# A change to a kernel

A Trainium2 kernel in Tile. Each change is traced through the code before it is run; then its result is given, and at the end why.

## The inputs

From the reference program:

~~~python
D_MODEL = 1024
BATCH = 1
SEQ = 256
DEPTH = 2
GRID_W = 64
CTX_LEN = 256
MIX_WIDTH = 2 * D_MODEL
SSD_WIDTH = D_MODEL
SSD_HEAD_DIM = 64
SSD_HEADS = SSD_WIDTH // SSD_HEAD_DIM
SSD_GROUPS = 2
SSD_HPG = SSD_HEADS // SSD_GROUPS
SSD_STATE = 128
SSD_CHUNK = 128
CONV_K = 3
CONV_CH = SSD_WIDTH + 2 * SSD_GROUPS * SSD_STATE
GLA_HEADS = 4
GLA_V_WIDTH = MIX_WIDTH - SSD_WIDTH
GLA_K_WIDTH = GLA_V_WIDTH // 2
GLA_DK = GLA_K_WIDTH // GLA_HEADS
GLA_DV = GLA_V_WIDTH // GLA_HEADS
GLA_GATE_RANK = 16
GLA_GATE_NORM = 16.0
GLA_CHUNK = 64
D_FF = 4 * D_MODEL
EPS = 1e-6
IN_COLS = (2 * SSD_WIDTH + 2 * SSD_GROUPS * SSD_STATE + 2 * SSD_HEADS
           + 2 * GLA_K_WIDTH + 2 * GLA_V_WIDTH + 2 * GLA_GATE_RANK)
kernel_name = 'hybrid_ssd_gla_prefix_dit_block'
_drawn_inputs = setup_inputs
def setup_inputs(seed: int = 0) -> dict:
    key = jax.random.key(seed)
    ks = jax.random.split(key, 24)
    D = D_MODEL
    f32 = jnp.float32
    def nrm(k, shape, scale):
        return jax.random.normal(k, shape, f32) * scale
    dt0 = jnp.exp(jax.random.uniform(ks[10], (DEPTH, 2, SSD_HEADS), f32)
                  * (math.log(0.1) - math.log(0.001)) + math.log(0.001))
    return {
        'x': nrm(ks[0], (BATCH, SEQ, D), 1.0),
        'c': nrm(ks[1], (BATCH, D), 1.0),
        'ctx': nrm(ks[2], (BATCH, CTX_LEN, D), 1.0),
        'c_ctx': nrm(ks[3], (D,), 1.0),
        'w_ada': nrm(ks[4], (DEPTH, D, 6 * D), 0.5 * D ** -0.5),
        'b_ada': nrm(ks[5], (DEPTH, 6 * D), 0.02),
        'norm1_g': 1.0 + nrm(ks[6], (DEPTH, D), 0.02),
        'w_in': nrm(ks[7], (DEPTH, D, IN_COLS), D ** -0.5),
        'conv_w': nrm(ks[8], (DEPTH, CONV_K, CONV_K, CONV_CH), 1.0 / CONV_K),
        'conv_b': nrm(ks[9], (DEPTH, CONV_CH), 0.02),
        'dt_bias': dt0 + jnp.log(-jnp.expm1(-dt0)),
        'a_log': jnp.log(jax.random.uniform(ks[11], (DEPTH, 2, SSD_HEADS), f32, minval=1.0, maxval=16.0)),
        'd_skip': 1.0 + nrm(ks[12], (DEPTH, 2, SSD_HEADS), 0.02),
        'ssd_norm_g': 1.0 + nrm(ks[13], (DEPTH, SSD_WIDTH), 0.02),
        'gla_w2': nrm(ks[14], (DEPTH, 2, GLA_GATE_RANK, GLA_K_WIDTH), GLA_GATE_RANK ** -0.5),
        'gla_b2': nrm(ks[15], (DEPTH, 2, GLA_K_WIDTH), 0.02),
        'gla_norm_g': 1.0 + nrm(ks[16], (DEPTH, GLA_DV), 0.02),
        'w_out': nrm(ks[17], (DEPTH, MIX_WIDTH, D), MIX_WIDTH ** -0.5),
        'norm2_g': 1.0 + nrm(ks[18], (DEPTH, D), 0.02),
        'w_ff1': nrm(ks[19], (DEPTH, D, D_FF), D ** -0.5),
        'w_ff2': nrm(ks[20], (DEPTH, D_FF, D), D_FF ** -0.5),
        'final_norm_g': 1.0 + nrm(ks[21], (D,), 0.02),
    }
def setup_inputs(seed=0):
    import zlib
    import numpy as np
    out = dict(_drawn_inputs(seed))
    spreads = {}
    factors = {'norm1_g': 4.978,
     'conv_b': 26.261,
     'd_skip': 200.0,
     'ssd_norm_g': 52.018,
     'gla_b2': 8.0,
     'gla_norm_g': 26.95,
     'norm2_g': 12.348,
     'final_norm_g': 20.732}
    for name, (base, spread) in spreads.items():
        noise = np.random.default_rng([zlib.crc32(name.encode()), seed]).standard_normal(out[name].shape)
        drawn = base * np.exp(spread * noise) if base else spread * noise
        out[name] = __import__('jax').numpy.asarray(drawn.astype(out[name].dtype))
    for name, factor in factors.items():
        out[name] = (out[name] * factor).astype(out[name].dtype)
    return out
~~~

## The kernel

This version passes the check below. Parts that the changes do not touch are left out, as marked.

~~~python
from contextlib import ExitStack
import concourse.bass as bass
import concourse.tile as tile
from concourse import mybir
from concourse.masks import make_identity
from concourse._compat import with_exitstack
F32 = mybir.dt.float32
BF16 = mybir.dt.bfloat16
F32R = mybir.dt.float32r
I32 = mybir.dt.int32
AF = mybir.ActivationFunctionType
ALU = mybir.AluOpType
PSUM = bass.MemoryType.PSUM
P = 128
D = 1024
KD = D // P
T = 512
EPS = 1e-6
C_Z, C_X, C_B, C_C, C_DT, C_Q, C_K, C_V, C_R, C_GA = (
    0, 1024, 2048, 2304, 2560, 2592, 3104, 3616, 4640, 5664)
@with_exitstack
def hybrid_kernel(ctx, tc, x, c, ctx_in, c_ctx, w_ada, b_ada, norm1_g, w_in, conv_w, conv_b,
# ... lines 23 to 25 left out
    V, S, G, PE = nc.vector, nc.scalar, nc.gpsimd, nc.tensor
    cp = ctx.enter_context(tc.tile_pool(name="cp", bufs=1))
    wp = ctx.enter_context(tc.tile_pool(name="wp", bufs=3))
    acc = ctx.enter_context(tc.tile_pool(name="acc", bufs=4, space=PSUM))
    spp = ctx.enter_context(tc.tile_pool(name="spp", bufs=4, space=PSUM))
    AHEAD = 700
    uid = [0]
    pool = [None]
    def nm(s):
        uid[0] += 1
        return f"{s}{uid[0]}"
    def spt():
        return spp.tile([P, 512], F32, tag="sp", name=nm("sp"))
    def act_(o, i, f, **kw):
        return S.activation(o, i, f, **kw)
    ident = cp.tile([P, P], F32, name="ident")
    make_identity(nc, ident)
    ones = cp.tile([P, 1], F32, name="ones")
    V.memset(ones, 1.0)
    mle_i = cp.tile([P, P], I32, name="mle_i")
    mge_i = cp.tile([P, P], I32, name="mge_i")
    mle = cp.tile([P, P], F32, name="mle")
    mge = cp.tile([P, P], F32, name="mge")
    for t_, sgn in ((mle_i, 1), (mle, 1), (mge_i, -1), (mge, -1)):
        G.memset(t_, 1)
        G.affine_select(t_, t_, pattern=[[sgn, P]], compare_op=ALU.is_ge, fill=0.0, base=0,
                        channel_multiplier=-sgn)
    m128 = cp.tile([P, 513], BF16, name="m128")
    m64 = cp.tile([P, 513], BF16, name="m64")
    for t_, s_ in ((m128, 128), (m64, 64)):
        V.memset(t_, 1.0)
        V.memset(t_[:, 0:513:s_], 0.0)
    sel = cp.tile([P, 48], F32R, name="sel")
    V.tensor_tensor(sel, ident[:, 0:48], ident[:, 64:112], op=ALU.add)
    comb = cp.tile([P, 2], F32, name="comb")
# ... lines 61 to 63 left out
    hT = cp.tile([P, KD, T], F32, name="hT")
    mods = [cp.tile([P, 48, 2], F32, name=f"mod{l}") for l in range(2)]
    gc1 = [cp.tile([P, KD, 2], F32, name=f"gc1_{l}") for l in range(2)]
    gc2 = [cp.tile([P, KD, 2], F32, name=f"gc2_{l}") for l in range(2)]
    cs = cp.tile([P, KD, 32], F32, name="cs")
    dtb = [cp.tile([48, 1], F32, name=f"dtb{l}") for l in range(2)]
    acol = [cp.tile([48, 1], F32, name=f"acol{l}") for l in range(2)]
    dsk = [cp.tile([P, 16], F32, name=f"dsk{l}") for l in range(2)]
    pA = cp.tile([P, P], F32, name="pA")
    pB = [cp.tile([P, 108], F32, name=f"pB{l}") for l in range(2)]
    pD = cp.tile([P, 84], F32, name="pD")
    with tc.tile_pool(name="st", bufs=1) as st:
        rD = st.tile([84, P], F32, name="rD")
# ... lines 77 to 85 left out
        for i in range(4):
            xt = st.tile([P, D], F32, name=f"xr{i}")
# ... lines 88 to 90 left out
        rA = st.tile([P, P], F32, name="rA")
# ... lines 92 to 94 left out
        rB = [st.tile([108, P], F32, name=f"rB{l}") for l in range(2)]
        for l in range(2):
            ld(rB[l], conv_w[l].rearrange("a b (f p) -> (a b f) p", p=P))
        dr = st.tile([P, 2, 2, 16], F32, name="dr")
        ld(dr, d_skip.unsqueeze(0).to_broadcast([P, 2, 2, 16]))
        for l in range(2):
# ... lines 101 to 107 left out
            V.tensor_scalar_mul(acol[l], acol[l], -1.0)
        def cols(dst, rows, n):
            ps = spt()
            PE.transpose(ps[:, 0:n], rows[0:n], ident[0:n, 0:n])
            V.tensor_copy(dst, ps[:, 0:n])
# ... lines 113 to 124 left out
    def bada(l, f):
        return pA[:, l * 48 + f:l * 48 + f + 1]
    cb_col = lambda l, f: pD[:, 16 + l * 12 + f:17 + l * 12 + f]
    sn_col = lambda l, f: pD[:, 40 + l * 8 + f:41 + l * 8 + f]
    b2_col = lambda l, d, h: pD[:, 56 + (l * 2 + d) * 4 + h:57 + (l * 2 + d) * 4 + h]
    fin_col = lambda f: pD[:, 72 + f:73 + f]
    gn_col = lambda l, f: pD[:, 80 + l * 2 + f:81 + l * 2 + f]
    cw_col = lambda l, ky, kx, f: pB[l][:, (ky * 3 + kx) * 12 + f:(ky * 3 + kx) * 12 + f + 1]
    def wraw(src, nk, ncol):
        raw = wp.tile([P, nk, ncol], F32, tag="wraw", name=nm("wr"))
        nc.sync.dma_start(raw, src.rearrange("(k p) c -> p k c", p=P))
        return raw
    def wsplit(raw, nk, ncol):
        hi = wp.tile([P, nk, ncol], F32R, tag="whi", name=nm("wh"))
        lo = wp.tile([P, nk, ncol], F32R, tag="wlo", name=nm("wl"))
        act_(hi, raw, AF.Copy)
        V.tensor_tensor(lo, raw, hi.bitcast(F32), op=ALU.subtract)
        return hi, lo
    def wblock(src, nk, ncol):
        with tc.high_priority(offset=AHEAD):
            return wsplit(wraw(src, nk, ncol), nk, ncol)
    def mm3(ps, a, b, start, stop):
        PE.matmul(ps, lhsT=a[0], rhs=b[0], start=start, stop=False)
        PE.matmul(ps, lhsT=a[0], rhs=b[1], start=False, stop=False)
        PE.matmul(ps, lhsT=a[1], rhs=b[0], start=False, stop=stop)
    def ada(l, blocks, rb=1):
        for b in blocks:
            ps = spt()
            for half in range(8 // rb):
                raw = pool[0].tile([P, rb, 512], F32, tag="t" if rb == 1 else "wada", name=nm("wa"))
                nc.sync.dma_start(raw, w_ada[l, half * rb * P:(half + 1) * rb * P, b * 512:b * 512 + 512]
                                  .rearrange("(k p) c -> p k c", p=P))
                for kk in range(rb):
                    k = half * rb + kk
                    j = k % 4
                    PE.matmul(ps[32 * j:32 * j + 32, :], lhsT=cs[:, k, :], rhs=raw[:, kk, :],
                              start=k < 4, stop=k >= 4, tile_position=(0, 32 * j))
            part = pool[0].tile([P, 512], F32, tag="t", name=nm("ada"))
            act_(part, ps, AF.Copy)
            p2 = spt()
            for i in range(4):
                PE.matmul(p2[:, 2 * i:2 * i + 2], lhsT=part[:, i * P:(i + 1) * P], rhs=comb,
                          start=True, stop=True)
            V.tensor_tensor(mods[l][:, b * 4:b * 4 + 4, :],
                            p2[:, 0:8].rearrange("p (a b) -> p a b", b=2),
                            pA[:, l * 48 + b * 4:l * 48 + b * 4 + 4].unsqueeze(2).to_broadcast([P, 4, 2]),
                            op=ALU.add)
    def gains(l, which):
        gc = (gc1, gc2)[which][l]
        s0 = 8 + 24 * which
        g0 = 96 + 16 * which + 8 * l
        V.scalar_tensor_tensor(gc, mods[l][:, s0:s0 + 8, :], 1.0,
                               pA[:, g0:g0 + 8].unsqueeze(2).to_broadcast([P, KD, 2]),
                               op0=ALU.add, op1=ALU.mult)
        return gc
    def rsqrt(src, n, mean, eps=EPS):
        v = cp.tile([P, n], F32, tag=f"rsv{n}", name=nm("rsv"), bufs=3)
        y = cp.tile([P, n], F32, tag=f"rsy{n}", name=nm("rsy"), bufs=3)
        t_ = cp.tile([P, n], F32, tag=f"rst{n}", name=nm("rst"), bufs=3)
        V.tensor_scalar(v, src, mean, eps, op0=ALU.mult, op1=ALU.add)
        act_(t_, v, AF.Ln)
        act_(y, t_, AF.Exp, scale=-0.5)
        V.tensor_tensor(t_, y, y, op=ALU.mult)
        V.tensor_tensor(t_, t_, v, op=ALU.mult)
        V.tensor_scalar(t_, t_, -0.5, 1.5, op0=ALU.mult, op1=ALU.add)
        V.tensor_tensor(y, y, t_, op=ALU.mult)
        return y
    def rms_stats(t0):
        n = (T - t0) // P
        ss = spt()
        for f in range(KD):
            sq = pool[0].tile([P, T], F32, tag="t", name=nm("sq"))
            act_(sq[:, t0:T], hT[:, f, t0:T], AF.Square)
            for i in range(n):
                PE.matmul(ss[:, i:i + 1], lhsT=sq[:, t0 + i * P:t0 + (i + 1) * P], rhs=ones,
                          start=f == 0 and i == 0, stop=f == KD - 1 and i == n - 1)
        return rsqrt(ss[:, 0:n], n, 1.0 / D)
    def segs(t0):
        return [(0, 256, 1), (256, 512, 0)] if t0 == 0 else [(256, 512, 0)]
    def norm_u(l, which, t0):
        y = rms_stats(t0)
        n = (T - t0) // P
        gc = gains(l, which)
        bc = spt()
        for i in range(n):
            PE.matmul(bc[:, t0 + i * P:t0 + (i + 1) * P], lhsT=y[:, i:i + 1].to_broadcast([P, P]),
                      rhs=ident, start=True, stop=True)
        u = []
        for f in range(KD):
            uh = pool[0].tile([P, T], F32R, tag="t", name=nm("uh"))
            ul = pool[0].tile([P, T], F32R, tag="t", name=nm("ul"))
            t_ = pool[0].tile([P, T], F32, tag="t", name=nm("nt"))
            V.tensor_tensor(t_[:, t0:T], hT[:, f, t0:T], bc[:, t0:T], op=ALU.mult)
            for a, b, v in segs(t0):
                V.tensor_scalar(t_[:, a:b], t_[:, a:b], gc[:, f, v:v + 1],
                                mods[l][:, 24 * which + f, v:v + 1], op0=ALU.mult, op1=ALU.add)
            act_(uh[:, t0:T], t_[:, t0:T], AF.Copy)
            V.tensor_tensor(ul[:, t0:T], t_[:, t0:T], uh[:, t0:T].bitcast(F32), op=ALU.subtract)
            u.append((uh, ul))
        return u
    def usl(u, k, a, b):
        return (u[k][0][:, a:b], u[k][1][:, a:b])
    def wsl(w, k, a, b):
        return (w[0][:, k, a:b], w[1][:, k, a:b])
    def proj_fm(w, u, c0, n, t0, evac, nk=KD):
        ncol = 256 if n % 256 == 0 else 128
        bk = 1024 // ncol
        for b in range(n // ncol):
            cc = c0 + b * ncol
            ws = [wblock(w[i * bk * P:(i + 1) * bk * P, cc:cc + ncol], bk, ncol) for i in range(nk // bk)]
            for f in range(ncol // P):
                ps = acc.tile([P, T], F32, tag="acc", name=nm("acc"))
                for k in range(nk):
                    mm3(ps[:, t0:T], wsl(ws[k // bk], k % bk, f * P, (f + 1) * P), usl(u, k, t0, T),
                        k == 0, k == nk - 1)
                with tc.high_priority(offset=AHEAD):
                    evac(b * (ncol // P) + f, ps)
    def proj_fk(w, u, c0, t0, evac, f0=0):
        pss = [acc.tile([P, T], F32, tag="acc", name=nm("acc")) for _ in range(4)]
        for b in range(4):
            wb = wblock(w[b * 2 * P:(b + 1) * 2 * P, c0:c0 + 512], 2, 512)
            for kk in range(2):
                k = b * 2 + kk
                for f in range(4):
                    mm3(pss[f][:, t0:T], wsl(wb, kk, f * P, (f + 1) * P), usl(u, k, t0, T), k == 0, k == KD - 1)
        for f in range(4):
            with tc.high_priority(offset=AHEAD):
                evac(f0 + f, pss[f])
    def proj_tm(w, u, c0, t0, evac):
        tl = list(range(t0 // P, 4))
        pss = {i: acc.tile([P, T], F32, tag="acc", name=nm("acc")) for i in tl}
        for b in range(4):
            wb = wblock(w[b * 2 * P:(b + 1) * 2 * P, c0:c0 + 512], 2, 512)
            for i in tl:
                for kk in range(2):
                    k = b * 2 + kk
                    mm3(pss[i], usl(u, k, i * P, (i + 1) * P), wsl(wb, kk, 0, 512), k == 0, k == KD - 1)
        for i in tl:
            with tc.high_priority(offset=AHEAD):
                evac(i, pss[i])
    def small(l, u):
        wv = w_in[l].rearrange("(k p) c -> p k c", p=P)
        w2 = mp.tile([112, 512], F32, tag="w2", name=nm("w2"), bufs=1)
        ps = acc.tile([P, T], F32, tag="acc", name=nm("acc"))
        for b in range(2):
            raw = wp.tile([P, 4, 112], F32, tag="wraw", name=nm("wr"))
# ... lines 271 to 281 left out
        ga = mp.tile([112, T], F32, tag="ga", name=nm("ga"), bufs=1)
        act_(ga[64:112], ps[64:112], AF.Copy)
        sA = mp.tile([112, T], F32, tag="t", name=nm("sA"))
        sB = mp.tile([112, T], F32, tag="t", name=nm("sB"))
        t1 = mp.tile([48, T], F32, tag="t", name=nm("t1"))
        t2 = mp.tile([48, T], F32, tag="t", name=nm("t2"))
        ahl = mp.tile([112, T], F32R, tag="ahl", name=nm("ahl"), bufs=1)
# ... lines 289 to 292 left out
        act_(t2, t2, AF.Exp, scale=-1.0)
        act_(t2, t2, AF.Ln, bias=1.0)
        V.scalar_tensor_tensor(t1, t1, 0.0, t2, op0=ALU.max, op1=ALU.add)
# ... lines 296 to 311 left out
        for s_ in (sA, sB):
# ... lines 313 to 315 left out
            tm = mp.tile([P, 4, 112], F32, tag=f"tm{len(tms)}", name=nm("tm"), bufs=1)
            act_(tm, pt[:, 0:448].rearrange("p (i r) -> p i r", r=112), AF.Copy)
            tms.append(tm)
        naf = mp.tile([P, 4, 16], F32, tag="naf", name=nm("naf"), bufs=1)
        V.tensor_scalar_mul(naf, tms[0][:, :, 0:16], -1.0)
        decs = []
        for d in range(2):
            pd = spt()
            row = P - 1 if d == 0 else 0
            for i in range(4):
                PE.matmul(pd[:, i * 16:i * 16 + 16], lhsT=ident[:, row:row + 1].to_broadcast([P, P]),
                          rhs=tms[1][:, i, 32 * d:32 * d + 16], start=True, stop=True)
            dec = mp.tile([P, 4, 16], F32, tag=f"dec{d}", name=nm("dec"), bufs=1)
            V.tensor_copy(dec, pd[:, 0:64].rearrange("p (i r) -> p i r", r=16))
            decs.append(dec)
        return dict(ga=ga, w2=w2, ahl=ahl, tm1=tms[0], naf=naf, tm2=tms[1], dec=decs)
    def mt(n="t"):
        return mp.tile([P, T], F32, tag="t", name=nm(n))
    def conv(l, f, ps, t0, dst):
        a = mt("cv")
        act_(a[:, t0:T], ps[:, t0:T], AF.Identity, bias=cb_col(l, f), scale=cw_col(l, 1, 1, f))
        if t0 == 0:
            for kx, o0, i0 in ((0, 1, 0), (2, 0, 1)):
                V.scalar_tensor_tensor(a[:, o0:o0 + 255], ps[:, i0:i0 + 255], cw_col(l, 1, kx, f),
                                       a[:, o0:o0 + 255], op0=ALU.mult, op1=ALU.add)
        a3 = a[:, 256:512].rearrange("p (y x) -> p y x", x=64)
        p3 = ps[:, 256:512].rearrange("p (y x) -> p y x", x=64)
        for ky in range(3):
            for kx in range(3):
                if ky == 1 and kx == 1:
                    continue
                y0, y1 = max(0, 1 - ky), min(4, 5 - ky)
                x0, x1 = max(0, 1 - kx), min(64, 65 - kx)
                V.scalar_tensor_tensor(a3[:, y0:y1, x0:x1],
                                       p3[:, y0 + ky - 1:y1 + ky - 1, x0 + kx - 1:x1 + kx - 1],
                                       cw_col(l, ky, kx, f), a3[:, y0:y1, x0:x1],
                                       op0=ALU.mult, op1=ALU.add)
        act_(dst[:, t0:T], a[:, t0:T], AF.Silu)
    def bcast(ap, n):
        return ap.unsqueeze(2).to_broadcast([ap.shape[0], ap.shape[1], n])
    def to_tok(src, dst):
        ps = spt()
        for i in range(4):
            PE.transpose(ps[:, i * P:(i + 1) * P], src[:, i * P:(i + 1) * P], ident)
        act_(dst, ps.rearrange("p (i c) -> p i c", c=P), AF.Copy)
    def to_heads(slabs, tl, gcol):
        t0 = tl[0] * P
        ps = spt()
        for i in tl:
            PE.transpose(ps[:, i * P:(i + 1) * P], slabs(i), ident)
        hh = mp.tile([P, T], F32R, tag="t", name=nm("hh"))
        hl = mp.tile([P, T], F32R, tag="t", name=nm("hl"))
        act_(hh[:, t0:T], ps[:, t0:T], AF.Copy, scale=gcol)
        V.scalar_tensor_tensor(hl[:, t0:T], ps[:, t0:T], gcol, hh[:, t0:T].bitcast(F32),
                               op0=ALU.mult, op1=ALU.subtract)
        return hh, hl
    def ssd_in(l, g, u, t0, after=None):
        r = {}
        xt = mp.tile([P, 4, 512], F32, tag="A", bufs=NA, name=nm("xt"))
        r["x"] = xt
        def evX(f, ps):
            sx = mt("sx")
            conv(l, g * 4 + f, ps, 0, sx)
            to_tok(sx, xt[:, :, f * P:(f + 1) * P])
        if after is not None:
            proj_fk(w_in[l], u, C_X + g * 512, 0, evX)
            r["sm"] = after()
        else:
            proj_fm(w_in[l], u, C_X + g * 512, 512, 0, evX)
        r["B"] = mt("BT")
        r["C"] = mt("CT")
        bt = mt("Bt").rearrange("p (i c) -> p i c", c=P)
        r["Bt"] = bt
        def evB(f, ps):
            conv(l, 8 + g, ps, 0, r["B"])
            to_tok(r["B"], bt)
        proj_fm(w_in[l], u, C_B + g * P, P, 0, evB)
        proj_fm(w_in[l], u, C_C + g * P, P, t0, lambda f, ps: conv(l, 10 + g, ps, t0, r["C"]))
        zt = mp.tile([P, 4, 512], F32, tag="A", bufs=NA, name=nm("zt"))
        r["z"] = zt
        proj_tm(w_in[l], u, C_Z + g * 512, t0, lambda i, ps: act_(zt[:, i, :], ps, AF.Silu))
        return r
    def ssd_scan(l, g, r, sm, t0):
        tl = list(range(t0 // P, 4))
        n = len(tl)
        BT, CT, Bt, xt, zt = r["B"], r["C"], r["Bt"], r["x"], r["z"]
        tm1, tm2, dec, ahl, naf = sm["tm1"], sm["tm2"], sm["dec"], sm["ahl"], sm["naf"]
        x4 = xt.rearrange("p i (h q) -> p i h q", q=64)
        y = mp.tile([P, 4, 512], F32, tag="A", bufs=NA, name=nm("y"))
        H = {}
        for d, order in ((0, (0, 1, 2, 3)), (1, (1, 0, 3, 2))):
            prev = None
            hst = mp.tile([P, 3, 512], F32, tag="A", bufs=NA, name=nm("H"))
            for idx, i in enumerate(order):
                H[d, i] = prev
                if idx == 3:
                    break
                xw = mt("xw")
                V.tensor_tensor(xw.rearrange("p (h q) -> p h q", q=64), x4[:, i],
                                bcast(tm2[:, i, 64 + 32 * d + 8 * g:72 + 32 * d + 8 * g], 64), op=ALU.mult)
                ps = spt()
                PE.matmul(ps, lhsT=Bt[:, i, :], rhs=xw, start=True, stop=True)
                nh = hst[:, idx]
                if prev is None:
                    act_(nh, ps, AF.Copy)
                else:
                    V.tensor_tensor(nh.rearrange("p (h q) -> p h q", q=64),
                                    prev.rearrange("p (h q) -> p h q", q=64),
# ... lines 424 to 429 left out
        for i in tl:
            for d in range(2):
                if H[d, i] is None:
                    continue
                ps = spt()
                PE.matmul(ps, lhsT=CT[:, i * P:(i + 1) * P], rhs=H[d, i], start=True, stop=True)
                e = bcast(tm2[:, i, 32 * d + 8 * g:32 * d + 8 * g + 8], 64)
                t_ = mt("yo")
                V.tensor_tensor(t_.rearrange("p (h q) -> p h q", q=64),
                                ps.rearrange("p (h q) -> p h q", q=64), e, op=ALU.mult)
                V.tensor_tensor(y[:, i], y[:, i], t_, op=ALU.add)
        pc = spt()
        for i in tl:
            PE.matmul(pc[:, i * P:(i + 1) * P], lhsT=BT[:, i * P:(i + 1) * P], rhs=CT[:, i * P:(i + 1) * P],
                      start=True, stop=True)
        cbf, cbb = mt("cbf"), mt("cbb")
        def v3(t_):
            return t_[:, t0:T].rearrange("p (i t) -> p i t", t=P)
        for dst, m in ((cbf, mle), (cbb, mge)):
            V.tensor_tensor(v3(dst), v3(pc), m.unsqueeze(1).to_broadcast([P, n, P]), op=ALU.mult)
        for hp in range(4):
            py = spt()
            for hh in range(2):
                hg = g * 8 + hp * 2 + hh
                gm = mt("gm")
                w = mt("w")
                for d in range(2):
                    pa = spt()
                    rr = 32 * d + hg
                    PE.matmul(pa[:, t0:T], lhsT=sel[0:112, rr:rr + 1].to_broadcast([112, P]),
                              rhs=ahl[:, t0:T], start=True, stop=True)
                    if d == 0:
                        for i in tl:
                            sl = slice(i * P, (i + 1) * P)
                            act_(gm[:, sl], pa[:, sl], AF.Identity, bias=naf[:, i, hg:hg + 1])
                    else:
                        for i in tl:
                            sl = slice(i * P, (i + 1) * P)
                            V.scalar_tensor_tensor(gm[:, sl], pa[:, sl], tm1[:, i, rr:rr + 1], gm[:, sl],
                                                   op0=ALU.subtract, op1=ALU.min)
                act_(gm[:, t0:T], gm[:, t0:T], AF.Exp)
                for i in tl:
                    sl = slice(i * P, (i + 1) * P)
                    act_(w[:, sl], cbf[:, sl], AF.Copy, scale=tm1[:, i, 64 + hg:65 + hg])
                    V.scalar_tensor_tensor(w[:, sl], cbb[:, sl], tm1[:, i, 96 + hg:97 + hg], w[:, sl],
                                           op0=ALU.mult, op1=ALU.add)
                V.tensor_tensor(w[:, t0:T], w[:, t0:T], gm[:, t0:T], op=ALU.mult)
                for i in tl:
                    PE.matmul(py[:, i * P + hh * 64:i * P + hh * 64 + 64], lhsT=w[:, i * P:(i + 1) * P],
# ... lines 479 to 481 left out
        ss = cp.tile([P, 4], F32, tag="ss", name=nm("ss"), bufs=2)
        for i in tl:
            V.tensor_tensor(y[:, i], y[:, i], zt[:, i], op=ALU.mult)
            act_(mt("sq"), y[:, i], AF.Square, accum_out=ss[:, i:i + 1])
        rs = rsqrt(ss[:, tl[0]:4], n, 1.0 / 512)
        for i in tl:
            V.tensor_scalar(y[:, i], y[:, i], rs[:, i - tl[0]:i - tl[0] + 1], None, op0=ALU.mult)
        return [to_heads(lambda i: y[:, i, f * P:(f + 1) * P], tl, sn_col(l, g * 4 + f)) for f in range(4)]
    def gla_in(l, p, u, t0):
        r = {"q": [], "k": []}
        def ev(key, t0_):
            def f_(f, ps):
                t_ = mt(key)
                act_(t_[:, t0_:T], ps[:, t0_:T], AF.Copy)
                r[key].append(t_)
            return f_
        proj_fm(w_in[l], u, C_K + p * 256, 256, 0, ev("k", 0))
        proj_fm(w_in[l], u, C_Q + p * 256, 256, t0, ev("q", t0))
        vt = mp.tile([P, 4, 512], F32, tag="A", bufs=NA, name=nm("vt"))
        rt = mp.tile([P, 4, 512], F32, tag="A", bufs=NA, name=nm("rt"))
        proj_tm(w_in[l], u, C_V + p * 512, 0, lambda i, ps: act_(vt[:, i, :], ps, AF.Copy))
        proj_tm(w_in[l], u, C_R + p * 512, t0, lambda i, ps: act_(rt[:, i, :], ps, AF.Silu))
        r["v"], r["r"] = vt, rt
        return r
    def gla_head(l, h, r, sm, t0):
        hh = h % 2
# ... lines 508 to 510 left out
        q, k, vt, rt = r["q"][hh], r["k"][hh], r["v"], r["r"]
        vsl = lambda i: vt[:, i, hh * 256:hh * 256 + 256]
        ql, kl, dc = [], [], []
        def v4(t_):
            return t_.rearrange("p (i s t) -> p i s t", s=2, t=64)
        for d in range(2):
            pg = spt()
            PE.matmul(pg, lhsT=sm["w2"][64 + 32 * d:80 + 32 * d, h * P:(h + 1) * P],
                      rhs=sm["ga"][64 + 32 * d:80 + 32 * d, :], start=True, stop=True)
            t1, t2 = mt("g1"), mt("g2")
            b2 = b2_col(l, d, h)
            V.tensor_scalar(t1, pg, b2, 0.0, op0=ALU.add, op1=ALU.min)
            act_(t2, pg, AF.Abs, bias=b2)
            act_(t2, t2, AF.Exp, scale=-1.0)
            act_(t2, t2, AF.Ln, bias=1.0)
            V.tensor_tensor(t1, t1, t2, op=ALU.subtract)
            if d == 0:
                V.tensor_tensor_scan(t2, m64[:, 0:T], t1, 0.0, op0=ALU.mult, op1=ALU.add)
            else:
                V.tensor_tensor_scan(t2[:, ::-1], m64[:, 1:T + 1][:, ::-1], t1[:, ::-1], 0.0,
                                     op0=ALU.mult, op1=ALU.add)
            act_(t1, t2, AF.Exp, scale=1.0 / 16)
            act_(t2, t2, AF.Exp, scale=-1.0 / 16)
            dd = mp.tile([P, 4, 2], F32, tag="dd", name=nm("dd"), bufs=4)
            e4 = v4(t1)
            V.tensor_copy(dd, e4[:, :, :, 63 if d == 0 else 0])
            qk = mp.tile([P, 2, 4, 3, 64], F32, tag="A", bufs=NA, name=nm("qk"))
            qq, kk = qk[:, 0], qk[:, 1]
            for s in range(2):
                V.scalar_tensor_tensor(qq[:, i0:4, 2 * s, :], v4(q)[:, i0:4, s], float(P) ** -0.5,
                                       e4[:, i0:4, s], op0=ALU.mult, op1=ALU.mult)
            V.tensor_tensor(kk[:, :, 0:3:2, :], v4(k), v4(t2), op=ALU.mult)
            first, second = (0, 1) if d == 0 else (1, 0)
            V.tensor_tensor(qq[:, i0:4, 1, :], qq[:, i0:4, 2 * second, :],
                            bcast(dd[:, i0:4, first], 64), op=ALU.mult)
# ... lines 546 to 550 left out
        sst = mp.tile([P, 2, 3, 256], F32, tag="A", bufs=NA, name=nm("St"))
        for d, order in ((0, (0, 1, 2, 3)), (1, (1, 0, 3, 2))):
            ko = 64 if d == 0 else 0
            pk = spt()
            km = mt("km")
            o3 = order[:3]
            for i in o3:
                PE.transpose(pk[:, i * P:(i + 1) * P], kl[d][:, i, ko:ko + P], ident)
            lo_, hi_ = min(o3) * P, (max(o3) + 1) * P
            if d == 0:
                act_(km[:, lo_:hi_], pk[:, lo_:hi_], AF.Copy)
            else:
                act_(km[:, 0:256], pk[:, 0:256], AF.Copy)
                act_(km[:, 384:512], pk[:, 384:512], AF.Copy)
            prev = None
            first, second = (0, 1) if d == 0 else (1, 0)
            for idx, i in enumerate(order):
                St[d, i] = prev
                if idx == 3:
                    break
                ps = spt()
                PE.matmul(ps[:, 0:256], lhsT=km[:, i * P:(i + 1) * P], rhs=vsl(i), start=True, stop=True)
                ns = sst[:, d, idx]
                d1 = dc[d][:, i, first:first + 1]
                d2 = dc[d][:, i, second:second + 1]
                if prev is None:
                    act_(ns, ps[:, 0:256], AF.Copy, scale=d2)
                else:
                    V.scalar_tensor_tensor(ns, prev, d1, ps[:, 0:256], op0=ALU.mult, op1=ALU.add)
                    V.tensor_scalar(ns, ns, d2, None, op0=ALU.mult)
                prev = ns
        att = []
        for d in range(2):
            pa = spt()
            for i in tl:
                for s in range(2):
                    PE.matmul(pa[64 * s:64 * s + 64, i * P:(i + 1) * P], lhsT=kl[d][:, i, 128 * s:128 * s + 64],
                              rhs=ql[d][:, i, 64 * s:64 * s + P], start=True, stop=True,
                              tile_position=(0, 64 * s))
            at = mt("at")
            G.memset(at, 0.0)
            m = mle_i if d == 0 else mge_i
            V.copy_predicated(at[:, t0:T].rearrange("p (i t) -> p i t", t=P),
                              m.unsqueeze(1).to_broadcast([P, n, P]),
                              pa[:, t0:T].rearrange("p (i t) -> p i t", t=P))
            att.append(at)
        V.tensor_tensor(att[0][:, t0:T], att[0][:, t0:T], att[1][:, t0:T], op=ALU.add)
        ss = cp.tile([P, 4], F32, tag="ss", name=nm("ss"), bufs=2)
        pos = {}
        for i in tl:
            if i % 2 == 0:
                po = spt()
            p_ = po[:, (i % 2) * 256:(i % 2) * 256 + 256]
            pos[i] = p_
            ops = [(att[0][:, i * P:(i + 1) * P], vsl(i))]
            for d in range(2):
                if St[d, i] is not None:
                    ops.append((ql[d][:, i, 64 * d:64 * d + P], St[d, i]))
            for j, (a, b) in enumerate(ops):
                PE.matmul(p_, lhsT=a, rhs=b, start=j == 0, stop=j == len(ops) - 1)
            act_(mt("sq")[:, 0:256], p_, AF.Square, accum_out=ss[:, i:i + 1])
        rs = rsqrt(ss[:, i0:4], n, 1.0 / 256)
        ozs = {}
        for i in tl:
            if i % 2 == 0:
                ozs[i] = mp.tile([P, 2, 256], F32, tag="t", name=nm("oz"))
                ozs[i + 1] = ozs[i]
            V.scalar_tensor_tensor(ozs[i][:, i % 2], pos[i], rs[:, i - i0:i - i0 + 1], rt[:, i, hh * 256:hh * 256 + 256],
                                   op0=ALU.mult, op1=ALU.mult)
        return [to_heads(lambda i: ozs[i][:, i % 2, f * P:(f + 1) * P], tl, gn_col(l, f)) for f in range(2)]
    def add_res(l, which, t0):
        def ev(f, ps):
            for a, b, v in segs(t0):
                V.scalar_tensor_tensor(hT[:, f, a:b], ps[:, a:b], mods[l][:, 16 + 24 * which + f, v:v + 1],
                                       hT[:, f, a:b], op0=ALU.mult, op1=ALU.add)
        return ev
    def out_part(l, row0, hd, t0):
        proj_fm(w_out[l, row0:row0 + 512], hd, 0, D, t0, add_res(l, 0, t0), nk=4)
    def ff(l, u, t0, hook):
        for qt in range(4):
            hid = []
            def ev(f, ps):
                hh = fp.tile([P, T], F32R, tag="t", name=nm("fh"))
                hl = fp.tile([P, T], F32R, tag="t", name=nm("fl"))
                t_ = fp.tile([P, T], F32, tag="t", name=nm("ft"))
                act_(t_[:, t0:T], ps[:, t0:T], AF.Relu)
                act_(hh[:, t0:T], t_[:, t0:T], AF.Square)
                V.tensor_tensor(t_[:, t0:T], t_[:, t0:T], t_[:, t0:T], op=ALU.mult)
                V.tensor_tensor(hl[:, t0:T], t_[:, t0:T], hh[:, t0:T].bitcast(F32), op=ALU.subtract)
                hid.append((hh, hl))
            if qt == 0:
                proj_fk(w_ff1[l], u, 0, t0, ev)
                proj_fm(w_ff1[l], u, 512, 512, t0, ev)
            else:
                proj_fm(w_ff1[l], u, qt * 1024, 1024, t0, ev)
            hook(qt)
            proj_fm(w_ff2[l, qt * 1024:(qt + 1) * 1024], hid, 0, D, t0, add_res(l, 1, t0))
    NA, NT = 7, 39
    with tc.tile_pool(name="sa", bufs=6, reuse_waits="tile") as sa:
        pool[0] = sa
        ada(0, range(0, 4), 4)
    for l in range(2):
        t0 = 0 if l == 0 else 256
        with tc.tile_pool(name=f"mp{l}", bufs=NT, reuse_waits="tile") as mp:
            pool[0] = mp
            u = norm_u(l, 0, 0)
            s0 = ssd_in(l, 0, u, t0, lambda: small(l, u))
            sm = s0["sm"]
            if l == 0:
                ada(0, (4, 5))
            hs0 = ssd_scan(l, 0, s0, sm, t0)
            s1 = ssd_in(l, 1, u, t0)
            out_part(l, 0, hs0, t0)
            hs1 = ssd_scan(l, 1, s1, sm, t0)
            g0 = gla_in(l, 0, u, t0)
            if l == 0:
                ada(0, range(6, 9))
            hg0 = gla_head(l, 0, g0, sm, t0) + gla_head(l, 1, g0, sm, t0)
            g1 = gla_in(l, 1, u, t0)
            if l == 0:
                ada(0, range(9, 12))
            hg1 = gla_head(l, 2, g1, sm, t0) + gla_head(l, 3, g1, sm, t0)
            out_part(l, 512, hs1, t0)
            out_part(l, 1024, hg0, t0)
            out_part(l, 1536, hg1, t0)
        with tc.tile_pool(name=f"fp{l}", bufs=54, reuse_waits="tile") as fp:
            pool[0] = fp
            u = norm_u(l, 1, t0)
            ff(l, u, t0, (lambda qt: ada(1, range(qt * 3, qt * 3 + 3))) if l == 0 else (lambda qt: None))
    with tc.tile_pool(name="op", bufs=4, reuse_waits="tile") as op:
        pool[0] = op
        pts = []
        for i in range(2):
            for b in range(2):
                pts.append((i, b, acc.tile([P, T], F32, tag="acc", name=nm("acc"))))
        for f in range(KD):
            V.tensor_scalar(hT[:, f, 0:256], hT[:, f, 256:T], fin_col(f), None, op0=ALU.mult)
            for i, b, ps in pts:
                if f // 4 == b:
                    PE.transpose(ps[:, f % 4 * P:f % 4 * P + P], hT[:, f, i * P:(i + 1) * P], ident)
        y = rms_stats(256)
        for i, b, ps in pts:
            ot = op.tile([P, 512], F32, tag="ot", name=nm("ot"))
# ... lines 694 to 698 left out
_INS = ['x', 'c', 'ctx', 'c_ctx', 'w_ada', 'b_ada', 'norm1_g', 'w_in', 'conv_w', 'conv_b', 'dt_bias', 'a_log',
        'd_skip', 'ssd_norm_g', 'gla_w2', 'gla_b2', 'gla_norm_g', 'w_out', 'norm2_g', 'w_ff1', 'w_ff2',
        'final_norm_g']
_OUTS = [((1, 256, 1024), 'float32')]
def kernel(**inputs):
# ... lines 704 to 710 left out
    for name in _INS:
        a = _np.ascontiguousarray(inputs[name])
        arrays[f"in_{name}_dram"] = a
        args.append(nc.dram_tensor(f"in_{name}_dram", a.shape, _mybir.dt.from_np(a.dtype), kind="ExternalInput").ap())
    for i, (shape, dtype) in enumerate(_OUTS):
        dt = _mybir.dt.from_np(_np.dtype(dtype))
        args.append(nc.dram_tensor(f"out_{i}_dram", shape, dt, kind="ExternalOutput").ap())
# ... lines 718 to 723 left out
~~~

## The check

Each version is built for the chip and then run in the instruction-level simulator with its race detector on. The run must end, and the outputs must be finite and agree with the reference within bounds. A version can fail by a data race, a semaphore race, a deadlock, NaN or inf, wrong values, a read of memory that it has not written, or a refusal by the build. The simulator fills memory that was never written with NaN and refuses most reads of bytes that still belong to an earlier tile. Tile gives a tile its slot at its first write; tiles of one tag take their slots in the order in which the code first writes them, while other ready work may be reordered; a deadlock over slots is found when the kernel is built. The race detector takes semaphore waits and drains, with what follows from them, as order. Queue order serves between TensorE's matmuls and transposes, except in the row-tile case below; on another engine it does not order a compute instruction's write after an earlier compute instruction's read, whatever the distance. It also counts as data races, when nothing orders them, two engines on one PSUM bank and 32-partition quadrant, reads included; two matmuls from different row tiles of one tiling mode into one bank and quadrant; and two Pool instructions in which different Q7 cores both read or both write the same 16 partitions, the cores being counted from each operand's start partition. A wait on an engine's compute instruction covers its earlier compute instructions. Most reads of SBUF or PSUM bytes last written under another tensor's name are refused, padding included.

## Change 1, to the kernel above

~~~diff
--- before.py
+++ after.py
@@ -140,28 +140,36 @@
         act_(hi, raw, AF.Copy)
         V.tensor_tensor(lo, raw, hi.bitcast(F32), op=ALU.subtract)
         return hi, lo
+    fill = []
+    nblk = [0]
     def wblock(src, nk, ncol):
+        nblk[0] += 1
+        if fill and nblk[0] % 4 == 0:
+            ada(*fill.pop(0))
         with tc.high_priority(offset=AHEAD):
             return wsplit(wraw(src, nk, ncol), nk, ncol)
     def mm3(ps, a, b, start, stop):
         PE.matmul(ps, lhsT=a[0], rhs=b[0], start=start, stop=False)
         PE.matmul(ps, lhsT=a[0], rhs=b[1], start=False, stop=False)
         PE.matmul(ps, lhsT=a[1], rhs=b[0], start=False, stop=stop)
-    def ada(l, blocks, rb=1):
+    def ada(l, blocks, rb=2):
         for b in blocks:
-            ps = spt()
+            ps = acc.tile([P, 512], F32, tag="acc", name=nm("acc"))
             for half in range(8 // rb):
-                raw = pool[0].tile([P, rb, 512], F32, tag="t" if rb == 1 else "wada", name=nm("wa"))
-                nc.sync.dma_start(raw, w_ada[l, half * rb * P:(half + 1) * rb * P, b * 512:b * 512 + 512]
-                                  .rearrange("(k p) c -> p k c", p=P))
+                src = w_ada[l, half * rb * P:(half + 1) * rb * P, b * 512:b * 512 + 512]
+                if rb == 2:
+                    raw = wraw(src, rb, 512)
+                else:
+                    raw = pool[0].tile([P, rb, 512], F32, tag="wada", name=nm("wa"))
+                    nc.sync.dma_start(raw, src.rearrange("(k p) c -> p k c", p=P))
                 for kk in range(rb):
                     k = half * rb + kk
                     j = k % 4
                     PE.matmul(ps[32 * j:32 * j + 32, :], lhsT=cs[:, k, :], rhs=raw[:, kk, :],
                               start=k < 4, stop=k >= 4, tile_position=(0, 32 * j))
-            part = pool[0].tile([P, 512], F32, tag="t", name=nm("ada"))
+            part = cp.tile([P, 512], F32, tag="part", name=nm("ada"))
             act_(part, ps, AF.Copy)
-            p2 = spt()
+            p2 = acc.tile([P, 512], F32, tag="acc", name=nm("acc"))
             for i in range(4):
                 PE.matmul(p2[:, 2 * i:2 * i + 2], lhsT=part[:, i * P:(i + 1) * P], rhs=comb,
                           start=True, stop=True)
@@ -331,8 +339,12 @@
         return dict(ga=ga, w2=w2, ahl=ahl, tm1=tms[0], naf=naf, tm2=tms[1], dec=decs)
     def mt(n="t"):
         return mp.tile([P, T], F32, tag="t", name=nm(n))
+    def bt_(n="b"):
+        return mp.tile([P, T], F32, tag="bc", bufs=7, name=nm(n))
+    def sc(n="s"):
+        return mp.tile([P, T], F32, tag="s", bufs=NS, name=nm(n))
     def conv(l, f, ps, t0, dst):
-        a = mt("cv")
+        a = mp.tile([P, T], F32, tag="cv", bufs=NC, name=nm("cv"))
         act_(a[:, t0:T], ps[:, t0:T], AF.Identity, bias=cb_col(l, f), scale=cw_col(l, 1, 1, f))
         if t0 == 0:
             for kx, o0, i0 in ((0, 1, 0), (2, 0, 1)):
@@ -350,7 +362,9 @@
                                        p3[:, y0 + ky - 1:y1 + ky - 1, x0 + kx - 1:x1 + kx - 1],
                                        cw_col(l, ky, kx, f), a3[:, y0:y1, x0:x1],
                                        op0=ALU.mult, op1=ALU.add)
+        dst = a if dst is None else dst
         act_(dst[:, t0:T], a[:, t0:T], AF.Silu)
+        return dst
     def bcast(ap, n):
         return ap.unsqueeze(2).to_broadcast([ap.shape[0], ap.shape[1], n])
     def to_tok(src, dst):
@@ -374,17 +388,16 @@
         xt = mp.tile([P, 4, 512], F32, tag="A", bufs=NA, name=nm("xt"))
         r["x"] = xt
         def evX(f, ps):
-            sx = mt("sx")
-            conv(l, g * 4 + f, ps, 0, sx)
+            sx = conv(l, g * 4 + f, ps, 0, None)
             to_tok(sx, xt[:, :, f * P:(f + 1) * P])
         if after is not None:
             proj_fk(w_in[l], u, C_X + g * 512, 0, evX)
             r["sm"] = after()
         else:
             proj_fm(w_in[l], u, C_X + g * 512, 512, 0, evX)
-        r["B"] = mt("BT")
-        r["C"] = mt("CT")
-        bt = mt("Bt").rearrange("p (i c) -> p i c", c=P)
+        r["B"] = bt_("BT")
+        r["C"] = bt_("CT")
+        bt = bt_("Bt").rearrange("p (i c) -> p i c", c=P)
         r["Bt"] = bt
         def evB(f, ps):
             conv(l, 8 + g, ps, 0, r["B"])
@@ -410,7 +423,7 @@
                 H[d, i] = prev
                 if idx == 3:
                     break
-                xw = mt("xw")
+                xw = sc("xw")
                 V.tensor_tensor(xw.rearrange("p (h q) -> p h q", q=64), x4[:, i],
                                 bcast(tm2[:, i, 64 + 32 * d + 8 * g:72 + 32 * d + 8 * g], 64), op=ALU.mult)
                 ps = spt()
@@ -434,7 +447,7 @@
                 ps = spt()
                 PE.matmul(ps, lhsT=CT[:, i * P:(i + 1) * P], rhs=H[d, i], start=True, stop=True)
                 e = bcast(tm2[:, i, 32 * d + 8 * g:32 * d + 8 * g + 8], 64)
-                t_ = mt("yo")
+                t_ = sc("yo")
                 V.tensor_tensor(t_.rearrange("p (h q) -> p h q", q=64),
                                 ps.rearrange("p (h q) -> p h q", q=64), e, op=ALU.mult)
                 V.tensor_tensor(y[:, i], y[:, i], t_, op=ALU.add)
@@ -442,7 +455,7 @@
         for i in tl:
             PE.matmul(pc[:, i * P:(i + 1) * P], lhsT=BT[:, i * P:(i + 1) * P], rhs=CT[:, i * P:(i + 1) * P],
                       start=True, stop=True)
-        cbf, cbb = mt("cbf"), mt("cbb")
+        cbf, cbb = sc("cbf"), sc("cbb")
         def v3(t_):
             return t_[:, t0:T].rearrange("p (i t) -> p i t", t=P)
         for dst, m in ((cbf, mle), (cbb, mge)):
@@ -451,8 +464,8 @@
             py = spt()
             for hh in range(2):
                 hg = g * 8 + hp * 2 + hh
-                gm = mt("gm")
-                w = mt("w")
+                gm = sc("gm")
+                w = sc("w")
                 for d in range(2):
                     pa = spt()
                     rr = 32 * d + hg
@@ -482,7 +495,7 @@
         ss = cp.tile([P, 4], F32, tag="ss", name=nm("ss"), bufs=2)
         for i in tl:
             V.tensor_tensor(y[:, i], y[:, i], zt[:, i], op=ALU.mult)
-            act_(mt("sq"), y[:, i], AF.Square, accum_out=ss[:, i:i + 1])
+            act_(sc("sq"), y[:, i], AF.Square, accum_out=ss[:, i:i + 1])
         rs = rsqrt(ss[:, tl[0]:4], n, 1.0 / 512)
         for i in tl:
             V.tensor_scalar(y[:, i], y[:, i], rs[:, i - tl[0]:i - tl[0] + 1], None, op0=ALU.mult)
@@ -491,7 +504,7 @@
         r = {"q": [], "k": []}
         def ev(key, t0_):
             def f_(f, ps):
-                t_ = mt(key)
+                t_ = bt_(key)
                 act_(t_[:, t0_:T], ps[:, t0_:T], AF.Copy)
                 r[key].append(t_)
             return f_
@@ -517,7 +530,7 @@
             pg = spt()
             PE.matmul(pg, lhsT=sm["w2"][64 + 32 * d:80 + 32 * d, h * P:(h + 1) * P],
                       rhs=sm["ga"][64 + 32 * d:80 + 32 * d, :], start=True, stop=True)
-            t1, t2 = mt("g1"), mt("g2")
+            t1, t2 = sc("g1"), sc("g2")
             b2 = b2_col(l, d, h)
             V.tensor_scalar(t1, pg, b2, 0.0, op0=ALU.add, op1=ALU.min)
             act_(t2, pg, AF.Abs, bias=b2)
@@ -552,7 +565,7 @@
         for d, order in ((0, (0, 1, 2, 3)), (1, (1, 0, 3, 2))):
             ko = 64 if d == 0 else 0
             pk = spt()
-            km = mt("km")
+            km = sc("km")
             o3 = order[:3]
             for i in o3:
                 PE.transpose(pk[:, i * P:(i + 1) * P], kl[d][:, i, ko:ko + P], ident)
@@ -587,7 +600,7 @@
                     PE.matmul(pa[64 * s:64 * s + 64, i * P:(i + 1) * P], lhsT=kl[d][:, i, 128 * s:128 * s + 64],
                               rhs=ql[d][:, i, 64 * s:64 * s + P], start=True, stop=True,
                               tile_position=(0, 64 * s))
-            at = mt("at")
+            at = sc("at")
             G.memset(at, 0.0)
             m = mle_i if d == 0 else mge_i
             V.copy_predicated(at[:, t0:T].rearrange("p (i t) -> p i t", t=P),
@@ -596,7 +609,7 @@
             att.append(at)
         V.tensor_tensor(att[0][:, t0:T], att[0][:, t0:T], att[1][:, t0:T], op=ALU.add)
         ss = cp.tile([P, 4], F32, tag="ss", name=nm("ss"), bufs=2)
-        pos = {}
+        pos, ozs = {}, {}
         for i in tl:
             if i % 2 == 0:
                 po = spt()
@@ -608,13 +621,12 @@
                     ops.append((ql[d][:, i, 64 * d:64 * d + P], St[d, i]))
             for j, (a, b) in enumerate(ops):
                 PE.matmul(p_, lhsT=a, rhs=b, start=j == 0, stop=j == len(ops) - 1)
-            act_(mt("sq")[:, 0:256], p_, AF.Square, accum_out=ss[:, i:i + 1])
+            if i % 2 == 0:
+                oz = sc("oz").rearrange("p (i c) -> p i c", c=256)
+            ozs[i] = oz
+            act_(oz[:, i % 2], p_, AF.Square, accum_out=ss[:, i:i + 1])
         rs = rsqrt(ss[:, i0:4], n, 1.0 / 256)
-        ozs = {}
         for i in tl:
-            if i % 2 == 0:
-                ozs[i] = mp.tile([P, 2, 256], F32, tag="t", name=nm("oz"))
-                ozs[i + 1] = ozs[i]
             V.scalar_tensor_tensor(ozs[i][:, i % 2], pos[i], rs[:, i - i0:i - i0 + 1], rt[:, i, hh * 256:hh * 256 + 256],
                                    op0=ALU.mult, op1=ALU.mult)
         return [to_heads(lambda i: ozs[i][:, i % 2, f * P:(f + 1) * P], tl, gn_col(l, f)) for f in range(2)]
@@ -626,7 +638,7 @@
         return ev
     def out_part(l, row0, hd, t0):
         proj_fm(w_out[l, row0:row0 + 512], hd, 0, D, t0, add_res(l, 0, t0), nk=4)
-    def ff(l, u, t0, hook):
+    def ff(l, u, t0):
         for qt in range(4):
             hid = []
             def ev(f, ps):
@@ -643,9 +655,8 @@
                 proj_fm(w_ff1[l], u, 512, 512, t0, ev)
             else:
                 proj_fm(w_ff1[l], u, qt * 1024, 1024, t0, ev)
-            hook(qt)
             proj_fm(w_ff2[l, qt * 1024:(qt + 1) * 1024], hid, 0, D, t0, add_res(l, 1, t0))
-    NA, NT = 7, 39
+    NA, NT, NS, NC = 6, 25, 8, 3
     with tc.tile_pool(name="sa", bufs=6, reuse_waits="tile") as sa:
         pool[0] = sa
         ada(0, range(0, 4), 4)
@@ -653,30 +664,32 @@
         t0 = 0 if l == 0 else 256
         with tc.tile_pool(name=f"mp{l}", bufs=NT, reuse_waits="tile") as mp:
             pool[0] = mp
+            if l == 0:
+                fill += [(0, (b,)) for b in range(4, 12)]
             u = norm_u(l, 0, 0)
             s0 = ssd_in(l, 0, u, t0, lambda: small(l, u))
             sm = s0["sm"]
-            if l == 0:
-                ada(0, (4, 5))
             hs0 = ssd_scan(l, 0, s0, sm, t0)
             s1 = ssd_in(l, 1, u, t0)
+            hs1 = ssd_scan(l, 1, s1, sm, t0)
             out_part(l, 0, hs0, t0)
-            hs1 = ssd_scan(l, 1, s1, sm, t0)
             g0 = gla_in(l, 0, u, t0)
-            if l == 0:
-                ada(0, range(6, 9))
             hg0 = gla_head(l, 0, g0, sm, t0) + gla_head(l, 1, g0, sm, t0)
             g1 = gla_in(l, 1, u, t0)
-            if l == 0:
-                ada(0, range(9, 12))
             hg1 = gla_head(l, 2, g1, sm, t0) + gla_head(l, 3, g1, sm, t0)
             out_part(l, 512, hs1, t0)
             out_part(l, 1024, hg0, t0)
             out_part(l, 1536, hg1, t0)
-        with tc.tile_pool(name=f"fp{l}", bufs=54, reuse_waits="tile") as fp:
+            while fill:
+                ada(*fill.pop(0))
+        with tc.tile_pool(name=f"fp{l}", bufs=56, reuse_waits="tile") as fp:
             pool[0] = fp
+            if l == 0:
+                fill += [(1, (b,)) for b in range(12)]
             u = norm_u(l, 1, t0)
-            ff(l, u, t0, (lambda qt: ada(1, range(qt * 3, qt * 3 + 3))) if l == 0 else (lambda qt: None))
+            ff(l, u, t0)
+            while fill:
+                ada(*fill.pop(0))
     with tc.tile_pool(name="op", bufs=4, reuse_waits="tile") as op:
         pool[0] = op
         pts = []
~~~

### Trace

1. Hunks in order.
- `wblock`: every fourth call traces one queued `ada` block from `fill`.
- `ada`: `ps` and `p2` move from tag `sp` to tag `acc` (4 banks); `raw` for `rb == 2` uses tag `wraw` (3 slots, [128, 2, 512]); `part` moves to `cp`, tag `part`, 1 slot.
- `bt_` (tag `bc`, 7 slots), `sc` (tag `s`, 8 slots), `conv` scratch (tag `cv`, 3 slots); Silu in place when `dst` is None.
- `ssd_in`: `evX` uses that in-place tile; B, C, Bt take `bc`.
- `ssd_scan`: xw, yo, cbf, cbb, gm, w, sq take `s`.
- `gla_in`: q, k take `bc`.
- `gla_head`: g1, g2, km, at take `s`; the Square writes into `oz`, tag `s`.
- `ff` loses `hook`.
- `NA` 7→6, `NT` 39→25; `fill` queued; `ssd_scan(l, 1)` now precedes `out_part(l, 0)`; `fp` 54→56.

2. Does `mp` fit? Per partition, before: `t` 39×2 KiB + `A` 7×8 KiB = 134 KiB. After: 50 + 48 + 14 + 16 + 6 = 134 KiB. `cp` gains 2 KiB and `fp` 4 KiB. The whole total cannot be formed, since lines of `cp` and `small` are left out. The printed lines show no overflow.

3. Where do the `ada` blocks land in layer 0? `fill` holds blocks 4 to 11. `wblock` calls 1–4 come from `proj_fk`, so block 4 is traced at call 4, with `b = 3`. The printed lines of `small` load through `wp.tile` directly; lines 271–281 are left out. Then B is call 5, C call 6, `proj_tm` 7–10 (block 5 at 8), `ssd_in(1)` 11–20 (blocks 6, 7, 8), `out_part` 21–24 (block 9).

4. Is `mods` written before it is read? `add_res(l, 0)` reads `mods[l][:, 16 + f]`, blocks 4 and 5, first at call 21. Both are traced by call 8. Blocks 10 and 11 follow at calls 28 and 32, ahead of `norm_u(l, 1, t0)`. The `wblock` calls of `ff`, with the `while fill` after it as a backstop, complete `mods[1]` before layer 1. Order holds here.

5. Can `ada` get an `acc` slot at call 4? `proj_fk` makes `pss`, four `acc` tiles, and the pool has `bufs=4`.
- `b = 0`, `kk = 0`: `mm3(pss[f]..., k == 0, ...)` for f = 0..3 first-writes all four, which takes all four slots.
- `b = 1`, `b = 2`: k = 2..5 accumulate into the same tiles.
- `b = 3`: `wblock` sees `nblk[0] = 4` and traces `ada(0, (4,))`, whose `ps` is the fifth `acc` tile. Its slot frees only after the `evac` of one of the four `pss` tiles, which needs the k = 6, 7 matmuls, traced after `ada`.
Program order alone does not close a cycle: k = 6, 7 are not first writes of an `acc` tile and may be reordered ahead of the blocked `ada` matmuls, provided their weights arrive.

6. Do those weights arrive? `ada` with `rb = 2` runs `half` 0..3, four `wraw` tiles W0..W3, then `wblock` makes W4, the `b = 3` weights. `wp` has `bufs=3`.
- The raws of `b = 0..2` are released after `wsplit`, so W0, W1, W2 get the three slots and their DMAs complete.
- W0 is read only by `PE.matmul(ps[32 * j:...], rhs=raw[:, kk, :])`, and W1, W2 likewise. These matmuls write `ps`, which has no slot.
- W3 waits for a release of W0..W2. Tiles of one tag are first written in code order, so W4 waits behind W3, whatever `high_priority` says.
The cycle: `ps` needs a `pss` release; the release needs `evac`; `evac` needs k = 6, 7; those need `wsplit` of W4; W4 needs a `wraw` slot; the slots are held until `ps` is written. No schedule escapes it, because every link is a slot or data dependency. This is a deadlock over slots.

7. Does it recur? At call 8, `proj_tm` with `t0 = 0` has `tl = [0, 1, 2, 3]`. Call 7 is `b = 0` and first-writes four `pss`; call 8 is `b = 1` and traces block 5 with all four banks held and k = 2..7 still needing `wraw`. In `ff`, `proj_fk` covers four consecutive calls, one a multiple of four; it holds the banks unless that call is `b = 0`. A shifted count from unseen lines would not remove call 4, which precedes `small`.

8. Does tag `t` fit in 25 slots? `u` holds 16 tiles until `gla_in(l, 1, ...)`. `hs0` holds 8, making 24. `ssd_scan(l, 1)` now produces `hs1`, 8 more, before `out_part(l, 0, hs0)` is traced. `out_part(l, 0)` writes `whi`, `wlo` and `acc` tiles after those of `ssd_in(1)`, needs no `t` tile, and so can run ahead and release `hs0`. Then 16 + 8 = 24 with `hs1` live until `out_part(l, 512)`. `gla_head(l, 0)` needs four more through `to_heads`, and one slot is free. Releasing `u` needs `gla_in(1)`: k and q take `bc` (4 for g0, 4 for g1, the eighth after head 0's q or k is released), and vt, rt take `A`. `A` holds vt0, rt0, two qk and sst, five of six; vt1 and rt1 are first written after head 1's qk and sst. Head 1 needs three `A` slots, freed by head 0's matmuls, so this may proceed, but head 0's `oz` and later `sp` tiles stay tied to `to_heads`, whose `ps` waits on `hh`, `hl` slots. Each `to_heads` call takes one `sp` bank: head 0 parks two banks, with `hl` of the first blocked. Head 1 keeps two banks, both taken by `po`, released after `ozs` are scaled; rt0 and vt0 then free. A second cycle is possible here but not shown, and the verdict does not need it.

9. Tag `s`, 8 slots. `ssd_scan` peaks at cbf, cbb, gm, w = 4 in program order. `gla_head` peaks at two `at` and two `oz`. Both fit.

10. New accesses. `act_(dst, a, AF.Silu)` with `dst = a` is elementwise over the same range, fully written by the Identity at `t0 = 0`. `oz[:, i % 2]` is written by the Square, overwritten by VectorE under the same name, then read by `to_heads`; `tl` starts at 0 or 2, so `oz` exists at each odd `i`, and both halves are written. `part` has one slot and is read by `p2`'s matmuls before the next block writes it. `ada`'s matmuls use column tiles (0, 32j) with `start=k < 4`, each opening its own quadrant. Operands are SBUF fp32 into PSUM, legal.

11. Weighing. The `acc`/`wraw` cycle of steps 5 and 6 is certain on every schedule and arises in the first projection of layer 0. A space refusal from the extra 2 and 4 KiB is possible but unshown and ranks below it, as does step 8. The forecast is that the build finds a deadlock over slots.

Verdict before the run: it deadlocks (chance of passing: 3 in 100).

### Result

The version deadlocked.

~~~text
DeadlockException: Deadlock detected!
Tile wr88_555 (needed by I-556, InstDMACopy from kernel.py::135) is waiting for a slot of tag 'wraw' of pool 'wp' (bufs=3); all of that tag's slots are held by wr85_543, wr86_547, wr87_551.
Tile acc84_542 (needed by I-545, InstMatmult from kernel.py::168) is waiting for a slot of tag 'acc' of pool 'acc' (bufs=4); all of that tag's slots are held by acc71_448, acc72_449, acc73_450, acc74_451.
If the tiles on a line above must be live at the same time, raise bufs= for their tag or give some of them another tag.
  line 731, in kernel: with _tile.TileContext(nc) as tc:
~~~

## Trying a fix

Steps 5 to 7 found it. acc84_542 is block 4's `ps`; acc71_448 to acc74_451 are `pss`; wr85_543, wr86_547, wr87_551 are W0 to W2; wr88_555 is W3. `ada` must precede `pss`, in `proj_tm` too; tag `sp` would snag on `to_heads`.

~~~diff
--- before.py
+++ after.py
@@ -143,8 +143,10 @@
     fill = []
     nblk = [0]
+    def feed(n):
+        before = nblk[0] // 4
+        nblk[0] += n
+        if fill and nblk[0] // 4 > before:
+            ada(*fill.pop(0))
     def wblock(src, nk, ncol):
-        nblk[0] += 1
-        if fill and nblk[0] % 4 == 0:
-            ada(*fill.pop(0))
         with tc.high_priority(offset=AHEAD):
             return wsplit(wraw(src, nk, ncol), nk, ncol)
@@ -240,4 +242,5 @@
         for b in range(n // ncol):
             cc = c0 + b * ncol
+            feed(nk // bk)
             ws = [wblock(w[i * bk * P:(i + 1) * bk * P, cc:cc + ncol], bk, ncol) for i in range(nk // bk)]
             for f in range(ncol // P):
@@ -249,4 +252,5 @@
                     evac(b * (ncol // P) + f, ps)
     def proj_fk(w, u, c0, t0, evac, f0=0):
+        feed(4)
         pss = [acc.tile([P, T], F32, tag="acc", name=nm("acc")) for _ in range(4)]
         for b in range(4):
@@ -261,4 +265,5 @@
     def proj_tm(w, u, c0, t0, evac):
         tl = list(range(t0 // P, 4))
+        feed(4)
         pss = {i: acc.tile([P, T], F32, tag="acc", name=nm("acc")) for i in tl}
         for b in range(4):
~~~

Each `ada` now waits only for earlier `acc` groups, whose weights are already traced. The count keeps one block per four weight loads; blocks 4 and 5 still precede `out_part(l, 0, hs0, t0)`. Tag `t` needs later projections to run ahead of `to_heads`, which the `acc`, `bc` and `A` counts permit. Left-out lines, the unformed space total and a second deadlock hidden by the first remain risks, but a pass is likelier than not. Chance of passing: 68 in 100.

The patched version passed the check.

The run confirms that the build now completes; the patched version was not run on a chip. The patch cures the fault. It gives up placing a block among the loads of `proj_fk` or `proj_tm`. No run tested one `feed` call alone, nor tag `sp` in this place, so that it would snag on `to_heads` is not shown. "waits only for earlier `acc` groups" is too narrow: `ada` also waits for a `wraw` slot and the one `part` slot. "must precede `pss`" is too strict: with five `wraw` slots W4 would have one beside W0 to W3, which breaks this cycle; that was not tried, and its space is not counted.

## Why change 1 failed

The rule, from the check's description, is that tiles of one tag are first written in the order of the code, so a tile that waits for its slot holds back every later tile of its tag, whatever its priority. In the kernel before the change, `ada` took its PSUM tiles from tag `sp` and stood between projections, so it never needed a bank that an unfinished projection held.

On a chip. The build stops while the instructions are being ordered, so no program exists and nothing reaches a chip.

The trace in hindsight. Step 6 decided it, on the slot count of step 5. Steps 2 and 3 rested partly on left-out lines of `cp` and `small`; call 4 does not depend on them. The patch changes no pool size or tag, so the patched version keeps the extra 2 and 4 KiB of step 2 and the `t` and `A` counts of step 8: neither doubt is a fault there. Step 9 counts one `at` too many for a head: `att[1]` is last read by the add into `att[0]`, before the first `oz` is written; that the tiles fit still holds. The recurrence at call 8 in step 7 was not run by itself; the message shows the first cycle, and the patched version moves both places.

To carry over. When work is injected through a helper called inside a loop that holds every slot of a tag, check whether the injected work needs that tag while filling another tag that the rest of the loop still has to write.
